# Row sums of squares and index-key transposes moved from TensorE to 16-bit-plane DMA transposes staged in `o`

A Trainium2 kernel in raw Bass, reviewed for correctness before it was run.

## The reference

~~~python
import math
import jax, jax.numpy as jnp
from jax import lax
import numpy as np
D_MODEL = 2048
BATCH = 1
SEQ = 256
DEPTH = 1
CHUNK = 64
D_MIX = D_MODEL
HEAD_DIM = 128
D_A = D_MIX // 2
D_B = D_MIX - D_A
H_A = D_A // HEAD_DIM
H_B = D_B // HEAD_DIM
LEFT_CHUNKS = 8
BAND = (LEFT_CHUNKS + 1) * CHUNK
MAX_REL = 128
IDX_H = 16
IDX_D = 64
TOPK_MAX = 256
Q_BLOCK = 128
EPS = 1e-6
SPLIT_SIZES = [D_A, D_A, D_A, D_A, D_B, D_B, D_B, D_B, IDX_H * IDX_D, IDX_D, IDX_H]
D_IN = sum(SPLIT_SIZES)
kernel_name = "hybrid_chunked_relpos_dsa_block"
def rms_norm(x, g):
    xf = x.astype(jnp.float32)
    y = xf * lax.rsqrt(jnp.mean(xf * xf, axis=-1, keepdims=True) + EPS)
    return (y * g.astype(jnp.float32)).astype(x.dtype)
def alibi_slopes(n_heads):
    return jnp.asarray([2.0 ** (-8.0 * (h + 1) / n_heads) for h in range(n_heads)], dtype=jnp.float32)
def chunked_relpos_attention(q, k, v, rel_bias):
    B, T, H, Dh = q.shape
    nc = T // CHUNK
    pad = LEFT_CHUNKS * CHUNK
    qc = q.reshape(B, nc, CHUNK, H, Dh)
    kp = jnp.pad(k, ((0, 0), (pad, 0), (0, 0), (0, 0)))
    vp = jnp.pad(v, ((0, 0), (pad, 0), (0, 0), (0, 0)))
    band = jnp.arange(nc)[:, None] * CHUNK + jnp.arange(BAND)[None, :]
    kb = kp[:, band]
    vb = vp[:, band]
    key_pos = band - pad
    q_pos = jnp.arange(T).reshape(nc, CHUNK)
    valid = key_pos >= 0
    rel = jnp.clip(q_pos[:, :, None] - key_pos[:, None, :], -MAX_REL, MAX_REL) + MAX_REL
    bias = rel_bias.astype(jnp.float32)[:, rel]
    s = jnp.einsum('bcqhd,bckhd->bhcqk', qc, kb).astype(jnp.float32) * (Dh ** -0.5) + bias[None]
    s = jnp.where(valid[None, None, :, None, :], s, -jnp.inf)
    p = jax.nn.softmax(s, axis=-1).astype(v.dtype)
    o = jnp.einsum('bhcqk,bckhd->bcqhd', p, vb)
    return o.reshape(B, T, H, Dh)
def dsa_sparse_attention(q, k, v, q_idx, k_idx, w_idx, slopes):
    B, T, H, Dh = q.shape
    top = min(TOPK_MAX, T // 4)
    nb = T // Q_BLOCK
    key_chunk = jnp.arange(T) // CHUNK
    idx_scale = (IDX_H ** -0.5) * (IDX_D ** -0.5)
    gather = jax.vmap(lambda arr, ii: arr[ii])
    def block(i):
        start = i * Q_BLOCK
        qb = lax.dynamic_slice_in_dim(q, start, Q_BLOCK, axis=1)
        qib = lax.dynamic_slice_in_dim(q_idx, start, Q_BLOCK, axis=1)
        wib = lax.dynamic_slice_in_dim(w_idx, start, Q_BLOCK, axis=1)
        q_pos = start + jnp.arange(Q_BLOCK)
        logits = jnp.einsum('bqhd,bsd->bqhs', qib, k_idx).astype(jnp.float32)
        score = jnp.einsum('bqh,bqhs->bqs', wib.astype(jnp.float32) * idx_scale, jax.nn.relu(logits))
        admissible = key_chunk[None, :] <= (q_pos // CHUNK)[:, None]
        score = jnp.where(admissible[None], score, -jnp.inf)
        sel_score, sel = lax.top_k(score, top)
        sel_valid = jnp.isfinite(sel_score)
        kg = gather(k, sel)
        vg = gather(v, sel)
        s = jnp.einsum('bqhd,bqjhd->bhqj', qb, kg).astype(jnp.float32) * (Dh ** -0.5)
        dist = jnp.abs(q_pos[None, :, None] - sel).astype(jnp.float32)
        s = s - slopes[None, :, None, None] * dist[:, None]
        s = jnp.where(sel_valid[:, None], s, -jnp.inf)
        p = jax.nn.softmax(s, axis=-1).astype(v.dtype)
        return jnp.einsum('bhqj,bqjhd->bqhd', p, vg)
    out = lax.map(block, jnp.arange(nb))
    return jnp.transpose(out, (1, 0, 2, 3, 4)).reshape(B, T, H, Dh)
def setup_inputs(seed: int = 0) -> dict:
    key = jax.random.key(seed)
    kx, kg, kin, krb, kout, kf = jax.random.split(key, 6)
    x = jax.random.normal(kx, (BATCH, SEQ, D_MODEL), jnp.float32)
    norm_gain = 1.0 + 0.01 * jax.random.normal(kg, (DEPTH, D_MODEL), jnp.float32)
    w_in = jax.random.normal(kin, (DEPTH, D_MODEL, D_IN), jnp.float32) * (D_MODEL ** -0.5)
    rel_bias = 0.5 * jax.random.normal(krb, (DEPTH, H_A, 2 * MAX_REL + 1), jnp.float32)
    w_out = jax.random.normal(kout, (DEPTH, D_MIX, D_MODEL), jnp.float32) * (D_MIX ** -0.5)
    final_gain = 1.0 + 0.01 * jax.random.normal(kf, (D_MODEL,), jnp.float32)
    return {"x": x, "norm_gain": norm_gain, "w_in": w_in, "rel_bias": rel_bias,
            "w_out": w_out, "final_gain": final_gain}
def reference(x, norm_gain, w_in, rel_bias, w_out, final_gain):
    B, T, _ = x.shape
    offsets = [int(o) for o in np.cumsum(SPLIT_SIZES)[:-1]]
    slopes = alibi_slopes(H_B)
    for l in range(DEPTH):
        h = rms_norm(x, norm_gain[l])
        proj = jnp.einsum('btd,de->bte', h, w_in[l])
        qa, ka, va, ga, qb, kb, vb, gb, qi, ki, wi = jnp.split(proj, offsets, axis=-1)
        heads = lambda t, n: t.reshape(B, T, n, HEAD_DIM)
        out_a = chunked_relpos_attention(heads(qa, H_A), heads(ka, H_A), heads(va, H_A), rel_bias[l])
        out_b = dsa_sparse_attention(heads(qb, H_B), heads(kb, H_B), heads(vb, H_B),
                                     qi.reshape(B, T, IDX_H, IDX_D), ki, wi, slopes)
        ya = out_a.reshape(B, T, D_A) * jax.nn.silu(ga)
        yb = out_b.reshape(B, T, D_B) * jax.nn.silu(gb)
        y = jnp.concatenate([ya, yb], axis=-1)
        x = x + jnp.einsum('bte,ed->btd', y, w_out[l])
    return rms_norm(x, final_gain)
_drawn_inputs = setup_inputs
def setup_inputs(seed=0):
    import zlib
    import numpy as np
    out = dict(_drawn_inputs(seed))
    spreads = {}
    factors = {}
    for name, (base, spread) in spreads.items():
        noise = np.random.default_rng([zlib.crc32(name.encode()), seed]).standard_normal(out[name].shape)
        drawn = base * np.exp(spread * noise) if base else spread * noise
        out[name] = __import__('jax').numpy.asarray(drawn.astype(out[name].dtype))
    for name, factor in factors.items():
        out[name] = (out[name] * factor).astype(out[name].dtype)
    return out
~~~

## The kernel before

This version passed the check below.

Parts that the change does not touch are left out, as marked.

~~~python
import concourse.bass as bass
from concourse import mybir
from contextlib import ExitStack
P = 128
D = 2048
T = 256
TM = T // P
KT = D // P
CB = 512
HD = 128
HEADS = 8
CHUNK = 64
MAX_REL = 128
IDX_H, IDX_D = 16, 64
TOP = 64
EPS = 1e-6
NARROW = IDX_D + IDX_H
WIDE = CB + NARROW
WIDE_STEP = 640
PART = CB // 2
REST = WIDE - PART
V_REST = CB - PART
QT = T - CHUNK
assert TOP == CHUNK
QK_SCALE = HD ** -0.5
IDX_SCALE = IDX_H ** -0.5 * IDX_D ** -0.5
BIG = 1e30
MASKED = -1e30
NOT_ADMITTED = -1e38
TAKEN = -3e38
G_TOKENS = 4
G_WIDE, G_QI, G_INDEX, G_VB, G_VA, G_QKA, G_GATE, G_OUT, G_END = 1, 2, 3, 8, 9, 10, 14, 18, 22
ROW_VB, VA_FIRST, ROW_VA = 6, 8, 9
UK = 2
UNITS = KT // UK
RING = 4
PAIRED = 4
HALVED = 2
PLAIN, BROAD = 0, 1
STARTS = ([(kind, u) for u in range(PAIRED) for kind in (PLAIN, BROAD)] +
          [(kind, u) for kind in (PLAIN, BROAD) for u in range(PAIRED, UNITS)])
PLAIN_END = STARTS.index((PLAIN, UNITS - 1)) + 1
SQUARES = {PLAIN_END - 4: (0, 1), PLAIN_END - 3: (2, 3), PLAIN_END - 2: (4, 5), PLAIN_END - 1: (6,), PLAIN_END: (7,)}
def hybrid_block(nc, xT, x, norm_gain, w_blocks, w_narrow, rel_bias, wo_blocks, final_gain, out):
# ... lines 45 to 47 left out
    ALU = mybir.AluOpType
    ACT = mybir.ActivationFunctionType
    AX = mybir.AxisListType
    ds = bass.ds
    with ExitStack() as ctx:
        def sb(name, shape, dt=f32):
            return ctx.enter_context(nc.sbuf_tensor(name, shape, dt))
        def pb(name, shape):
            return ctx.enter_context(nc.psum_tensor(name, shape, f32))
        def sem(name):
            return ctx.enter_context(nc.semaphore(name))
# ... lines 59 to 86 left out
        top1 = sb("top1", [P, 8])
        top0 = sb("top0", [P, 8])
        carrier = sb("carrier", [P, 1])
        dist = sb("dist", [P, T])
        dist1 = sb("dist1", [P, T])
        dist0 = sb("dist0", [P, P])
        bias = sb("bias", [P, HEADS, T])
        bias_ext = sb("bias_ext", [HEADS, 3 * P])
        neg_slope = sb("neg_slope", [P, HEADS])
        ones_mat = sb("ones_mat", [P, P])
        rk = sb("rk", [P, T])
        q_rate = sb("q_rate", [P, TM])
        q_unit = sb("q_unit", [P, TM])
        idx_rate = sb("idx_rate", [P, TM])
        w_early = sb("w_early", [P, IDX_H])
        i_half = sb("i_half", [P, P])
        ones = sb("ones", [P, 1])
        probs = sb("probs", [P, 2, P + T])
        p0, p1 = probs[:, :, 0:P], probs[:, :, P:P + T]
        pT0, pT1 = probs_T[:, :, 0:T], probs_T[:, :, T:T + P]
        neg_max = sb("neg_max", [P, 2, 2])
        neg_top = sb("neg_top", [P, 2, 2])
        p_sum = sb("p_sum", [P, 2, 2])
        p_inv = sb("p_inv", [P, 2, 2])
        t_gate = sb("t_gate", [P, TM, CB])
        relu1 = t_gate[:, 0, :].rearrange("p (h t) -> p h t", h=2)
        relu0 = t_gate[:, 1, 0:2 * P].rearrange("p (h t) -> p h t", h=2)
        z = sb("z", [P, TM, CB])
        gate = z[:, :, :].rearrange("p h (f t) -> p h f t", f=2)
        ident = sb("ident", [P, P])
        gain = sb("gain", [P, KT])
        fgain = sb("fgain", [P, D])
        ssq = sb("ssq", [P, TM])
        rstd = sb("rstd", [P, TM])
        zsq = sb("zsq", [P, TM, 4])
        zpart = sb("zpart", [P, TM])
        zrstd = sb("zrstd", [P, TM])
        xT_land = qk[:, :, :].rearrange("p c t -> p (c t)").rearrange("p (k t) -> p k t", k=KT)
        acc = pb("acc", [P, 4 * CB])
# ... lines 126 to 144 left out
        cleared = sem("cleared")
        patterned = sem("patterned")
        a0_done = sem("a0_done")
        ahi_done = sem("ahi_done")
        alo_done = sem("alo_done")
        half_hi = sem("half_hi")
        half_lo = sem("half_lo")
        squared = sem("squared")
        summed = sem("summed")
        diag_step = sem("diag_step")
        ssq_made = sem("ssq_made")
        std_done = sem("std_done")
        rstd_done = sem("rstd_done")
        w_scaled = sem("w_scaled")
        kit_done = sem("kit_done")
        aux_read = [sem(f"aux{i}_read") for i in range(4)]
        v_hi_done = sem("v_hi_done")
        acc_out = [sem("acc0_out"), sem("acc1_out")]
        feat_out = sem("feat_out")
        low_out = sem("low_out")
        rated = sem("rated")
        raw_max = sem("raw_max")
        q_staged = sem("q_staged")
        qk_rest = sem("qk_rest")
# ... lines 169 to 213 left out
        vector_scaled = sem("vector_scaled")
        proj_out = sem("proj_out")
        proj_split = sem("proj_split")
        proj_turned = sem("proj_turned")
        proj_joined = sem("proj_joined")
        ext_dram = nc.dram_tensor("ext_dram", (HEADS, 3 * P), f32, kind="Internal").ap()
        AUX0_INDEX, AUX0_PAIRS = 1, 9
        AUX1_INDEX, AUX1_PAIRS = 1, 5
        N_LATE, N_GATE, N_END = 4, 8, 12
        AUX3_PAIRS = 1
        HALF = CHUNK
        def flat(t):
            return t.rearrange("p a b -> p (a b)")
        v0_hi_flat, v0_lo_flat, v1_flat = (flat(t[:, :, :]) for t in (v0_hi, v0_lo, v1))
        o_flat = o[:, :, :, :].rearrange("p b m c -> p (b m c)")
        x_square = o_flat.rearrange("p (u c) -> p u c", u=UNITS)
        x_sum = x_square[:, 0, :]
        v_half = x_square[:, 3, :].rearrange("p (m c) -> p m c", m=TM)
        bias_back = o_flat[:, D:2 * D].rearrange("p (h k) -> p h k", h=HEADS)
        w_hi4 = hi_slots[:, :, 0:UK * CB].rearrange("p r (k c) -> p r k c", k=2 * UK)
        w_lo4 = lo_slots[:, :, 0:UK * CB].rearrange("p r (k c) -> p r k c", k=2 * UK)
        raw_wide = raw_slots[:, :, :].rearrange("p r (k c) -> p r k c", k=UK)
        hi_wide, lo_wide = (t[:, :, :].rearrange("p r (k c) -> p r k c", k=UK) for t in (hi_slots, lo_slots))
        nhi_flat, nlo_flat = parts_hi[:, :], parts_lo[:, :]
        ki_hi, ki_both = nhi_flat[:, 0:2 * T], nhi_flat[:, 4 * T:5 * T]
        qi_twice = (nhi_flat[:, 2 * T:2 * T + 2 * QT], nlo_flat[:, 0:2 * QT])
        qi_lo = nlo_flat[:, 2 * T:2 * T + 2 * QT]
        rows = (slice(0, IDX_D), slice(IDX_D, P))
# ... lines 242 to 244 left out
        WORDS = 2 * (P + T)
        planes = flat(qiT[:, :, :]).bitcast(u16)[:, 0:2 * WORDS].rearrange("p (s n) -> p s n", s=2)
        planes_T = flat(qiT[:, :, :]).bitcast(u16)[:, 2 * WORDS:4 * WORDS].rearrange("p (s n) -> p s n", s=2)
        def halves(words):
            return flat(words[:, :, :]).bitcast(u16).rearrange("p (n s) -> p s n", s=2)
        PROJ_WORDS = 4 * T
# ... lines 251 to 268 left out
        VECTOR_PARTS = ((0, slice(0, D // 2)), (0, slice(D // 2, D)), (1, slice(0, CB)), (1, slice(CB, 2 * CB)),
                        (1, slice(2 * CB, 1408)))
        SCALAR_PART = slice(1408, D)
        V_COLUMNS = (slice(0, PART), slice(PART, CB))
        block = ctx.enter_context(nc.Block())
        @block.sync
        def _(sp):
            def load(u, src):
                sp.dma_start(w_raw[:, u % RING, :], src).then_inc(w_landed[u % RING], 16)
            def load_features(u, rows):
                half, j = u // 4, u % 4
                c = (j % 2) * CB + half * T
                sp.dma_start(w_raw[:, u % RING, :].rearrange("p (q c) -> p q c", q=4),
                             rows[:, 4 * (j // 2):4 * (j // 2) + 4, c:c + T]).then_inc(w_landed[u % RING], 16)
            def load_narrow(p, u):
                sp.dma_start(raw_wide[:, p % RING, :, CB:WIDE],
                             w_narrow[:, u * UK * NARROW:(u + 1) * UK * NARROW].rearrange("p (k c) -> p k c", k=UK)
                             ).then_inc(nw_landed[p % RING], 16)
            def load_xT(u):
                k = slice(UK * u, UK * u + UK)
                sp.dma_start(xT_land[:, k, :], xT[:, k, :]).then_inc(xT_landed[u], 16)
            for u in range(HALVED):
                for kk in range(UK):
                    c = slice(kk * CB, kk * CB + CB)
                    landed = half_landed if kk == 0 else w_landed
                    if u == 0 and kk == 1:
                        sp.dma_start(xT_land[:, 1, :], xT[:, 1, :]).then_inc(xT_landed[0], 16)
                    sp.dma_start(w_raw[:, 2 * u, c], w_blocks[VA_FIRST, u, :, c]).then_inc(landed[2 * u], 16)
                    if kk == 0:
                        load_narrow(2 * u + 1, u)
                    sp.dma_start(raw_wide[:, 2 * u + 1, kk, 0:CB],
                                 w_blocks[ROW_VB, u, :, c]).then_inc(landed[2 * u + 1], 16)
                load_xT(u + 1)
            for p, (kind, u) in enumerate(STARTS):
                if p >= 2 * HALVED:
                    sp.wait_ge(lo_done, p - RING + 1)
                    if kind == PLAIN:
                        load(p, w_blocks[VA_FIRST, u, :, :])
                        if u + 1 < UNITS:
                            load_xT(u + 1)
                    else:
                        load_narrow(p, u)
                        sp.dma_start(raw_wide[:, p % RING, :, 0:CB],
                                     w_blocks[ROW_VB, u, :, :].rearrange("p (k c) -> p k c", k=UK)
                                     ).then_inc(w_landed[p % RING], 16)
            def turn_planes(pair):
                sp.wait_ge(planes_made, pair + 1)
                sp.dma_start_transpose(flat(planes_T).rearrange("p (t q) -> p t q", q=P),
                                       flat(planes)).then_inc(planes_turned, 16)
            def feature_block(g, row):
                for u in range(UNITS):
                    sp.wait_ge(lo_done, g * UNITS + (u - RING + 1))
                    load_features(u, w_blocks[ds(row, 1), :, :, :].rearrange("o u p c -> p (o u) c"))
            def token_block(g, row, pair=None, n=None):
                for u in range(UNITS):
                    sp.wait_ge(lo_done, g * UNITS + (u - RING + 1))
                    load(u, w_blocks[ds(row, 1), u, :, :].rearrange("o p c -> (o p) c"))
                    if u == 2 and pair is not None:
                        turn_planes(pair)
                    if u == 6 and n is not None:
                        turn_projection(n)
            def turn_projection(n):
                sp.wait_ge(proj_split, n + 1)
                source, turned = proj_planes(n)
                sp.dma_start_transpose(flat(turned).rearrange("p (t q) -> p t q", q=P),
                                       flat(source)).then_inc(proj_turned, 16)
            with sp.Fori(G_QI, G_TOKENS) as g:
                feature_block(g, g - G_QI)
            for g in range(G_TOKENS, G_VA):
                token_block(g, g - G_QI if g < G_VB else ROW_VB + 1, n=g - G_TOKENS - 1 if g > G_TOKENS else None)
            token_block(G_VA, ROW_VA)
            token_block(G_QKA, G_QKA)
            for pair in range(HEADS - 1):
                g = pair + G_QKA + 1
                token_block(g, g, pair, pair + N_LATE)
            def out_unit(g, u):
                sp.wait_ge(lo_done, g * UNITS + (u - RING + 1))
                load(u, wo_blocks[ds(g - G_OUT, 1), u, :, :].rearrange("o p c -> (o p) c"))
            for u in range(UNITS):
# ... lines 348 to 353 left out
                for u in range(UNITS):
                    out_unit(g, u)
            for n, (m, c) in enumerate(VECTOR_PARTS):
                sp.wait_ge(vector_scaled, n + 1)
                sp.dma_start(out[m * P:m * P + P, c], z_gain[:, m, c]).then_inc(out_landed, 16)
            sp.wait_ge(out_landed, 16 * (len(VECTOR_PARTS) + 1))
        @block.gpsimd
        def _(pool):
            pool.dma_start(gain[:, :], norm_gain).then_inc(gain_landed, 16)
            nc.gpsimd.memset(ident[:, :], 0.0).then_inc(cleared, 1)
            nc.gpsimd.memset(ones[:, :], 1.0).then_inc(cleared, 1)
            nc.gpsimd.memset(ones_mat[:, :], 1.0).then_inc(cleared, 1)
            for h in range(HEADS):
                nc.gpsimd.memset(neg_slope[:, h:h + 1], -(2.0 ** (-8.0 * (h + 1) / HEADS))).then_inc(cleared, 1)
            pool.wait_ge(cleared, 3 + HEADS)
            nc.gpsimd.affine_select(out=ident[:, :], in_=ident[:, :], compare_op=ALU.not_equal, fill=1.0,
                                    base=0, pattern=[[-1, P]], channel_multiplier=1).then_inc(patterned, 1)
            nc.gpsimd.iota(dist[:, :], pattern=[[-1, T]], base=P, channel_multiplier=1,
                           allow_small_or_imprecise_dtypes=True).then_inc(patterned, 1)
            pool.wait_ge(xT_landed[UNITS - 1], 16)
            pool.dma_start(bias_ext[:, 0:2 * MAX_REL + 1], rel_bias).then_inc(row_landed, 16)
            pool.wait_ge(ext_ready, 1)
            pool.dma_start(ext_dram, bias_ext[:, :]).then_inc(ext_stored, 16)
            def split_q(i):
                pool.wait_ge(feat_out, i + 1)
                for h in range(2):
                    nc.gpsimd.tensor_tensor(qi_twice[h][rows[h], :], qiT[rows[h], i, :],
                                            ones[rows[h], :].broadcast_to((IDX_D, 2 * QT)),
                                            ALU.mult).then_inc(qhi_done, 1)
                for h in range(2):
                    pool.wait_ge(qhi_done, 2 * i + h + 1)
                    pool.dma_start(qi_twice[h][rows[1 - h], :], qi_twice[h][rows[h], :]).then_inc(qi_doubled, 16)
                for h in range(2):
                    nc.gpsimd.tensor_tensor(qi_lo[rows[h], :], qiT[rows[h], i, :],
                                            qi_twice[h][rows[h], :].bitcast(f32), ALU.subtract).then_inc(qnow_ready, 1)
            split_q(0)
            pool.wait_ge(ext_stored, 16)
            pool.wait_ge(summed, UNITS)
            windows = bass.AP(tensor=ext_dram.tensor, offset=ext_dram.offset + 1,
                              ap=[[1, P], [3 * P, HEADS], [1, T]])
            pool.dma_start(bias_back, windows).then_inc(bias_landed, 16)
            for i in range(1, 4):
                pool.wait_ge(iscored0, i)
                split_q(i)
            pool.dma_start(fgain[:, :], final_gain.partition_broadcast(P)).then_inc(fgain_landed, 16)
            def split_projection(n):
                pool.wait_ge(proj_out, n + 1)
                nc.gpsimd.tensor_copy(proj_planes(n)[0], halves(z)).then_inc(proj_split, 1)
                pool.wait_ge(proj_split, n + 1)
            pool.wait_ge(qnow_ready, 8)
            def join_late(n):
                pool.wait_ge(proj_turned, 16 * n + 16)
                nc.gpsimd.tensor_copy(proj_home(n), proj_planes(n)[1].rearrange("p s (c n) -> p s c n", c=2)
                                      ).then_inc(proj_joined, 1)
# ... lines 408 to 417 left out
        def _(pe):
# ... lines 419 to 512 left out
            for p, (kind, u) in enumerate(STARTS):
                if p >= 2 * HALVED:
                    pe.wait_ge(alo_done, UK * u + UK)
                    pe.wait_ge(lo_done, p + 1)
                    for k in range(UK * u, UK * u + UK):
                        if kind == PLAIN:
                            plain_pass(p, k, a_hi, hi_slots)
                            plain_pass(p, k, a_hi, lo_slots)
                            last = plain_pass(p, k, a_lo, hi_slots, stop=(k == KT - 1))
                        else:
                            last = broad_tile(p, k)
                    last.then_inc(mm_done, 1)
                if p == PLAIN_END:
                    pe.wait_ge(cleared, 3 + HEADS)
                    pe.wait_ge(summed, UNITS)
                    nc.tensor.matmul(aux[2][:, 0:T], ones_mat[:, :], x_sum[:, 0:T], start=True,
                                     stop=True).then_inc(ssq_made, 1)
            both_out(1)
            for u in range(UNITS):
                if u == 4:
                    both_out(2)
                feature_unit(G_QI, u, CHUNK)
                if u == 5:
                    pe.wait_ge(patterned, 1)
                    pe.wait_ge(aux_read[1], 1)
                    for m in range(TM):
                        last = nc.tensor.transpose(aux[0][:, m * P:m * P + P], ki_nat[:, m, :], ident[:, :])
                    last.then_inc(kit_done, 1)
            def index_late(i, c):
                pe.wait_ge(klo_done, 1)
                pe.wait_ge(kboth_done, 1)
                pe.wait_ge(qnow_ready, 2 * i + 2)
                pe.wait_ge(qi_doubled, 32 * i + 32)
                pe.wait_ge(aux_read[0], 2 * i + (AUX0_INDEX + c))
                t1 = slice(P + c * P, P + c * P + P)
                nc.tensor.matmul(aux[0][:, :], qi_lo[:, t1], ki_hi, start=True, stop=False)
                for h in range(2):
# ... lines 550 to 552 left out
            def index_early(i):
                pe.wait_ge(aux_read[1], i + AUX1_INDEX)
                early = [t[:, 0:P] for t in (qi_lo, *qi_twice)]
                nc.tensor.matmul(aux[1][:, 0:2 * P], early[0], ki_hi.rearrange("p (h t) -> p h t", h=2)[:, :, 0:P],
# ... lines 557 to 574 left out
            for i in range(1, 4):
# ... lines 576 to 578 left out
                else:
                    pe.wait_ge(proj_out, g - G_TOKENS - 1)
                for u in range(UNITS):
                    unit(g, u)
# ... lines 583 to 587 left out
            with pe.Fori(G_VB - 1, G_VA + 1) as g:
                pe.wait_ge(proj_out, g - (G_TOKENS + 1))
                for u in range(UNITS):
                    unit(g, u)
            def score_pair(pair, k_chunk):
                pe.wait_ge(q_staged, pair + 1)
                pe.wait_ge(aux_read[0], pair + AUX0_PAIRS)
                pe.wait_ge(aux_read[1], AUX1_PAIRS)
                if pair > 0:
                    pe.wait_ge(biased, pair)
# ... lines 598 to 600 left out
                    nc.tensor.matmul(late, q_hi[:, h, :], k_hi[:, h, :], start=True, stop=False)
                    nc.tensor.matmul(late, q_hi[:, h, :], k_lo[:, h, :], start=False, stop=False)
                    nc.tensor.matmul(late, q_lo[:, h, :], k_hi[:, h, :], start=False, stop=True)
                for h in range(2):
                    last = nc.tensor.matmul(aux[1][:, h * P:h * P + P], q_early[:, h, :],
                                            flat(qk[:, ds(k_chunk, 1), h * T:h * T + P]), start=True, stop=True)
                last.then_inc(scored, 1)
            def value_pair(pair):
                pe.wait_ge(pt_lo_done, pair + 1)
                pe.wait_ge(aux_read[3], pair + AUX3_PAIRS)
                heads = [slice(2 * pair * HD + h * HD, 2 * pair * HD + (h + 1) * HD) for h in range(2)]
                for h, c in enumerate(heads):
                    nc.tensor.matmul(aux[3][:, h * T + P:h * T + T], v1_flat[:, c], pT1[:, h, :],
                                     start=(h == 0), stop=False, skip_group_check=True)
                for h, c in enumerate(heads):
                    dst = aux[3][:, h * T:h * T + T]
                    rows_hi, rows_lo = pT_hi[:, h * T:h * T + T], pT_lo[:, h * T:h * T + T]
                    nc.tensor.matmul(dst, v0_hi_flat[:, c], rows_hi, start=False, stop=False, skip_group_check=True)
                    nc.tensor.matmul(dst, v0_lo_flat[:, c], rows_hi, start=False, stop=False, skip_group_check=True)
# ... lines 620 to 660 left out
        def _(act):
# ... lines 662 to 690 left out
            for u in range(HALVED):
                for kk in range(UK):
# ... lines 693 to 698 left out
                    if k > 0:
                        a_part(k)
                    act.wait_ge(landed[2 * u], 16)
                    nc.scalar.activation(w_hi[:, 2 * u, kk, :], w_raw[:, 2 * u, kk * CB:kk * CB + CB],
                                         ACT.Copy).then_inc((half_hi, hi_done)[kk], 1)
                    if kk == 0:
                        act.wait_ge(nw_landed[2 * u + 1], 16)
                    act.wait_ge(landed[2 * u + 1], 16)
                    nc.scalar.activation(hi_wide[:, 2 * u + 1, kk, 0:WIDE], raw_wide[:, 2 * u + 1, kk, :],
                                         ACT.Copy).then_inc((half_hi, hi_done)[kk], 1)
# ... lines 709 to 715 left out
                        for k in range(UK * u, UK * u + UK):
                            a_part(k)
                        split_hi(0, p)
                    else:
                        split_hi_wide(p)
                    for v in SQUARES.get(p, ()):
                        square_x(v)
                if p == len(STARTS) - 2:
                    nc.scalar.preload_act_table(ACT.Sqrt)
            act.wait_ge(aux_read[3], 1)
            nc.scalar.activation(rstd[:, :], ssq[:, :], ACT.Sqrt).then_inc(std_done, 1)
            act.wait_ge(rstd_done, 1)
            act.wait_ge(mm_done, PLAIN_END)
            nc.scalar.activation(v0_hi_flat[:, 2 * CB:3 * CB], acc[:, 0:CB], ACT.Copy,
                                 scale=rstd[:, 0:1]).then_inc(v_hi_done, 1)
            nc.scalar.preload_act_table(ACT.Exp)
            for c in range(4):
                split_hi(G_QI, c)
            act.wait_ge(mm_done, G_WIDE * UNITS + UNITS)
            act.wait_ge(halves_added, 1)
            for c, src in zip(V_COLUMNS, (acc[:, 2 * CB:2 * CB + PART], aux[0][:, 0:V_REST])):
                last = nc.scalar.activation(v0_hi_flat[:, c], src, ACT.Copy, scale=rstd[:, 0:1])
            last.then_inc(v_hi_done, 1)
            for c in range(4, 8):
                split_hi(G_QI, c)
                if c == 6:
                    features_low(G_QI, 0, QT)
            split_hi(G_QI, 8)
            split_hi(G_QI, 9)
            act.wait_ge(aux_read[0], 1)
            nc.scalar.activation(ki_hi, flat(ki_bd[:, :, :]), ACT.Copy).then_inc(khi_done, 1)
            nc.scalar.activation(ki_both[rows[0], :], ki_bd[rows[0], 0, :], ACT.Copy).then_inc(kboth_done, 1)
            split_hi(G_QI, 10)
            split_hi(G_QI, 11)
            features_low(G_QI, 1, QT)
            split_hi(G_QI, 12)
            split_hi(G_QI, 13)
            def late_relu(i, c):
                act.wait_ge(iscored, 2 * i + (c + 1))
                act.wait_ge(isum_done, 2 * i + (c + 1))
                nc.scalar.activation(flat(relu1[:, :, :]), aux[0][:, :], ACT.Relu).then_inc(aux_read[0], 1)
            def early_relu(i):
                act.wait_ge(iscored0, i + 1)
                act.wait_ge(isum0_done, i + 1)
                nc.scalar.activation(flat(relu0[:, :, :]), aux[1][:, 0:2 * P], ACT.Relu).then_inc(aux_read[1], 1)
            def projection_out(g):
                act.wait_ge(mm_done, g * UNITS + UNITS)
# ... lines 763 to 936 left out
        def _(dve):
# ... lines 938 to 989 left out
            def add_square(u):
                dve.wait_ge(squared, u + 1)
                if u > 1:
                    dve.wait_ge(summed, u - 1)
                nc.vector.tensor_tensor(x_sum, x_sum, x_square[:, u, :], ALU.add).then_inc(summed, 1)
            for p, (kind, u) in enumerate(STARTS):
                if p >= 2 * HALVED:
# ... lines 997 to 1000 left out
                    else:
                        split_lo_wide(p)
                    for v in SQUARES.get(p - 1, ()):
                        if v > 0:
                            add_square(v)
                    if p == PLAIN_END + 1:
                        dve.wait_ge(summed, UNITS - 1)
                        nc.vector.tensor_tensor(x_sum[:, 0:T], x_sum[:, 0:T], x_sum[:, T:2 * T],
                                                ALU.add).then_inc(summed, 1)
            nc.vector.memset(iscore1[:, :], 0.0).then_inc(isum_done, 1)
            nc.vector.memset(iscore0[:, :], 0.0).then_inc(isum0_done, 1)
            dve.wait_ge(patterned, 2)
            nc.vector.scalar_tensor_tensor(dist[:, :], dist[:, :], -1.0, dist[:, :], ALU.mult,
                                           ALU.max).then_inc(pen_step, 1)
            dve.wait_ge(ssq_made, 1)
            nc.vector.tensor_scalar(rk[:, :], aux[2][:, 0:T], 1.0 / D, EPS, ALU.mult, ALU.add).then_inc(aux_read[2], 1)
            dve.wait_ge(aux_read[2], 1)
            own = dist1[:, :].rearrange("p (m t) -> p m t", m=TM)
            nc.vector.tensor_tensor(own, rk[:, :].rearrange("p (m t) -> p m t", m=TM),
                                    ident[:, :].unsqueeze(1).broadcast_to((P, TM, P)), ALU.mult).then_inc(diag_step, 1)
            dve.wait_ge(diag_step, 1)
            nc.vector.tensor_reduce(ssq[:, :], own, AX.X, ALU.add).then_inc(aux_read[3], 1)
            dve.wait_ge(std_done, 1)
            nc.vector.reciprocal(rstd[:, :], rstd[:, :]).then_inc(rstd_done, 1)
            dve.wait_ge(rstd_done, 1)
            nc.vector.tensor_scalar(q_rate[:, :], rstd[:, :], QK_SCALE, None, ALU.mult).then_inc(rated, 1)
            nc.vector.scalar_tensor_tensor(idx_rate[:, :], rstd[:, :], IDX_SCALE, rstd[:, :], ALU.mult,
                                           ALU.mult).then_inc(rated, 1)
            dve.wait_ge(rated, 2)
            nc.vector.reciprocal(q_unit[:, :], q_rate[:, :]).then_inc(rated, 1)
            dve.wait_ge(mm_done, PLAIN_END)
            block_out(0, 1, slice(2 * CB, 3 * CB))
            dve.wait_ge(row_landed, 16)
            last_bias = bias_ext[:, 2 * MAX_REL:2 * MAX_REL + 1]
            nc.vector.tensor_copy(bias_ext[:, 2 * MAX_REL + 1:3 * P],
                                  last_bias.broadcast_to((HEADS, P - 1))).then_inc(ext_ready, 1)
            for c in range(4):
                split_lo(G_QI, c)
# ... lines 1039 to 1042 left out
            for m in range(TM):
                bank = (TM + m) * CB
                dve.wait_ge(half_moved, m + 1)
                nc.vector.tensor_tensor(acc[:, bank:bank + PART], acc[:, bank:bank + PART], v_half[:, m, :],
                                        ALU.add).then_inc(halves_added, 1)
            dve.wait_ge(halves_added, 2)
            nc.vector.tensor_scalar(v1_flat[:, V_COLUMNS[0]], acc[:, 3 * CB:3 * CB + PART], rstd[:, 1:2], None,
# ... lines 1050 to 1056 left out
                                           v0_hi_flat[:, V_COLUMNS[1]].bitcast(f32), ALU.mult, ALU.subtract)
            split_lo(G_QI, 4)
            nc.vector.tensor_scalar(w_early[:, :], aux[0][:, V_REST + IDX_D:REST], idx_rate[:, 0:1], None,
                                    ALU.mult).then_inc(w_scaled, 1)
            nc.vector.tensor_scalar(w_idx1[:, :], aux[1][:, V_REST + IDX_D:REST], idx_rate[:, 1:2], None, ALU.mult)
            for m in range(TM):
                for h in range(2):
                    last = nc.vector.tensor_scalar(ki_nat[:, m, h * IDX_D:(h + 1) * IDX_D],
                                                   aux[m][:, V_REST:V_REST + IDX_D], rstd[:, m:m + 1], None, ALU.mult)
            last.then_inc(aux_read[1], 1)
            dve.wait_ge(w_scaled, 1)
            for f in range(2):
                nc.vector.tensor_copy(w_idx0[rows[f], :, :],
                                      w_early[CHUNK:P, :].rearrange("p (i f h) -> p i f h", i=4, f=2)[:, :, f, :])
            for c in range(5, 8):
                split_lo(G_QI, c)
                if c == 6:
                    queries_out(G_QI, 0, 0)
            split_lo(G_QI, 8)
            split_lo(G_QI, 9)
            dve.wait_ge(kit_done, 1)
            dve.wait_ge(zeroed, 3)
            nc.vector.tensor_copy(ki_bd[0:IDX_D, 0, :], aux[0][0:IDX_D, 0:T])
            nc.vector.tensor_copy(ki_bd[IDX_D:P, 1, :], aux[0][IDX_D:P, 0:T]).then_inc(aux_read[0], 1)
            split_lo(G_QI, 10)
            split_lo(G_QI, 11)
            queries_out(G_QI, 1, 1)
            dve.wait_ge(khi_done, 1)
            nc.vector.tensor_tensor(ki_both[rows[1], :], ki_bd[rows[1], 1, :], ki_hi[rows[1], T:2 * T].bitcast(f32),
                                    ALU.subtract).then_inc(klo_done, 1)
            split_lo(G_QI, 12)
            split_lo(G_QI, 13)
            def split_projection(n):
                dve.wait_ge(proj_out, n + 1)
                nc.vector.tensor_copy(proj_planes(n)[0], halves(z)).then_inc(proj_split, 1)
            for i in range(4):
                g = i + G_INDEX
# ... lines 1094 to 1098 left out
                def late_sum(c):
                    dve.wait_ge(aux_read[0], 2 * i + (AUX0_INDEX + c + 1))
                    dve.wait_ge(isum_done, 2 * i + (c + 1))
                    for h in range(2):
# ... lines 1103 to 1105 left out
                        nc.vector.scalar_tensor_tensor(
                            iscore1[:, :], relu1[:, h, :], w_idx1[:, head:head + 1], iscore1[:, :],
                            ALU.mult, ALU.add).then_inc((isum_step, isum_done)[h], 1)
                def early_sum():
                    dve.wait_ge(aux_read[1], i + (AUX1_INDEX + 1))
                    dve.wait_ge(isum0_done, i + 1)
                    for h in range(2):
# ... lines 1113 to 1177 left out
            for h in (0, HEADS // 2):
                nc.vector.tensor_copy(bias[:, h:h + HEADS // 2, :],
                                      bias_back[:, h:h + HEADS // 2, ::-1]).then_inc(bias_turned, 1)
            dve.wait_ge(bias_turned, 2)
            nc.vector.memset(bias[0:HALF, :, T - CHUNK:T], MASKED).then_inc(bias_masked, 1)
# ... lines 1183 to 1196 left out
            dve.wait_ge(pen_step, 3)
            nc.vector.tensor_tensor(dist1[:, :], dist1[:, :], dist[:, :], ALU.add).then_inc(pen_step, 1)
            nc.vector.tensor_tensor(dist0[:, :], dist0[:, :], dist[:, P:T], ALU.add).then_inc(pen_step, 1)
            dve.wait_ge(pen_step, 5)
            dve.wait_ge(rated, 3)
            for d, m in ((dist1, 1), (dist0, 0)):
                nc.vector.tensor_scalar(d[:, :], d[:, :], q_unit[:, m:m + 1], None, ALU.mult).then_inc(pen_step, 1)
            dve.wait_ge(bias_masked, 1)
            dve.wait_ge(pen_step, 7)
            dve.wait_ge(cleared, 3 + HEADS)
            def maxima(pair, rated_max):
                for t, p in enumerate((p1, p0)):
                    if t == 0:
                        dve.wait_ge(aux_read[0], pair + (AUX0_PAIRS + 1))
                    else:
                        dve.wait_ge(biased, pair + 1)
                    last = nc.vector.tensor_reduce(neg_max[:, t, :], p[:, :, :], AX.X, ALU.max, negate=True)
                    if rated_max:
                        last.then_inc(raw_max, 1)
# ... lines 1216 to 1219 left out
            def bias_b(pair):
# ... lines 1221 to 1223 left out
                for t, (p, d, bank, n) in enumerate(((p1, dist1, aux[0], T), (p0, dist0, aux[1], P))):
                    for h in range(2):
                        last = nc.vector.scalar_tensor_tensor(p[:, h, :], d[:, :], neg_slope[:, ds(2 * pair + h, 1)],
                                                              bank[:, h * n:h * n + n], ALU.mult, ALU.add)
                    last.then_inc(aux_read[0] if t == 0 else biased, 1)
            def bias_a(i):
                pair = i + 4
                dve.wait_ge(scored, pair + 1)
                dve.wait_ge(planes_made, pair)
                nc.vector.scalar_tensor_tensor(p1[:, :, :], aux[0][:, :].rearrange("p (h k) -> p h k", h=2),
                                               q_rate[:, 1:2], bias[:, ds(2 * i, 2), :], ALU.mult,
                                               ALU.add).then_inc(aux_read[0], 1)
                nc.vector.scalar_tensor_tensor(p0[:, :, :], aux[1][:, 0:2 * P].rearrange("p (h k) -> p h k", h=2),
                                               q_rate[:, 0:1], bias[:, ds(2 * i, 2), P:T], ALU.mult,
                                               ALU.add).then_inc(biased, 1)
            def normalise(pair):
                dve.wait_ge(exp_done, pair + 1)
                nc.vector.reciprocal(flat(p_inv[:, :, :]), flat(p_sum[:, :, :])).then_inc(inv_done, 1)
                dve.wait_ge(inv_done, pair + 1)
                for t, p in enumerate((p1, p0)):
# ... lines 1244 to 1347 left out
_OFFSETS = {"qa": 0, "ka": 1024, "va": 2048, "ga": 3072, "qb": 4096, "kb": 5120, "vb": 6144, "gb": 7168, "qi": 8192}
_STREAM = ["qi", "qb", "kb", "vb", "va", "qa", "ka", "gb", "ga"]
def kernel(x, norm_gain, w_in, rel_bias, w_out, final_gain):
# ... lines 1351 to 1371 left out
    args = [nc.dram_tensor(name, a.shape, mybir.dt.from_np(a.dtype), kind="ExternalInput").ap()
            for name, a in arrays.items()]
    out = nc.dram_tensor("out", (T, D), mybir.dt.float32, kind="ExternalOutput").ap()
# ... lines 1375 to 1378 left out
~~~

## The change

The change takes the ones-matrix matmul for the RMS statistic and the identity transposes of the index keys off TensorE. Each fp32 block is split into two u16 planes on VectorE, turned by `dma_start_transpose` on the sync queue, and rejoined by a strided copy. This removes `ones_mat`, `ident`, `rk` and the PSUM round trips. The staging planes reuse columns of `o`, which is still scratch at that stage.

~~~diff
--- before.py
+++ after.py
@@ -92,10 +92,8 @@
         dist0 = sb("dist0", [P, P])
         bias = sb("bias", [P, HEADS, T])
         bias_ext = sb("bias_ext", [HEADS, 3 * P])
         neg_slope = sb("neg_slope", [P, HEADS])
-        ones_mat = sb("ones_mat", [P, P])
-        rk = sb("rk", [P, T])
         q_rate = sb("q_rate", [P, TM])
         q_unit = sb("q_unit", [P, TM])
         idx_rate = sb("idx_rate", [P, TM])
         w_early = sb("w_early", [P, IDX_H])
@@ -112,9 +110,8 @@
         relu1 = t_gate[:, 0, :].rearrange("p (h t) -> p h t", h=2)
         relu0 = t_gate[:, 1, 0:2 * P].rearrange("p (h t) -> p h t", h=2)
         z = sb("z", [P, TM, CB])
         gate = z[:, :, :].rearrange("p h (f t) -> p h f t", f=2)
-        ident = sb("ident", [P, P])
         gain = sb("gain", [P, KT])
         fgain = sb("fgain", [P, D])
         ssq = sb("ssq", [P, TM])
         rstd = sb("rstd", [P, TM])
@@ -150,14 +147,19 @@
         half_hi = sem("half_hi")
         half_lo = sem("half_lo")
         squared = sem("squared")
         summed = sem("summed")
-        diag_step = sem("diag_step")
+        sums_split = sem("sums_split")
+        sums_turned = sem("sums_turned")
+        sums_joined = sem("sums_joined")
+        ssq_step = sem("ssq_step")
         ssq_made = sem("ssq_made")
+        keys_split = sem("keys_split")
+        keys_turned = sem("keys_turned")
+        keys_made = sem("keys_made")
         std_done = sem("std_done")
         rstd_done = sem("rstd_done")
         w_scaled = sem("w_scaled")
-        kit_done = sem("kit_done")
         aux_read = [sem(f"aux{i}_read") for i in range(4)]
         v_hi_done = sem("v_hi_done")
         acc_out = [sem("acc0_out"), sem("acc1_out")]
         feat_out = sem("feat_out")
@@ -219,17 +221,22 @@
         ext_dram = nc.dram_tensor("ext_dram", (HEADS, 3 * P), f32, kind="Internal").ap()
         AUX0_INDEX, AUX0_PAIRS = 1, 9
         AUX1_INDEX, AUX1_PAIRS = 1, 5
         N_LATE, N_GATE, N_END = 4, 8, 12
-        AUX3_PAIRS = 1
+        AUX3_PAIRS = 0
         HALF = CHUNK
         def flat(t):
             return t.rearrange("p a b -> p (a b)")
         v0_hi_flat, v0_lo_flat, v1_flat = (flat(t[:, :, :]) for t in (v0_hi, v0_lo, v1))
         o_flat = o[:, :, :, :].rearrange("p b m c -> p (b m c)")
         x_square = o_flat.rearrange("p (u c) -> p u c", u=UNITS)
         x_sum = x_square[:, 0, :]
         v_half = x_square[:, 3, :].rearrange("p (m c) -> p m c", m=TM)
+        def small(n):
+            return o_flat[:, 2 * CB + n * T:2 * CB + n * T + T]
+        sum_planes, sum_planes_T, key_planes, key_planes_T = (
+            small(n).bitcast(u16).rearrange("p (s n) -> p s n", s=2) for n in (0, 1, 3, 4))
+        sum_words = small(2)
         bias_back = o_flat[:, D:2 * D].rearrange("p (h k) -> p h k", h=HEADS)
         w_hi4 = hi_slots[:, :, 0:UK * CB].rearrange("p r (k c) -> p r k c", k=2 * UK)
         w_lo4 = lo_slots[:, :, 0:UK * CB].rearrange("p r (k c) -> p r k c", k=2 * UK)
         raw_wide = raw_slots[:, :, :].rearrange("p r (k c) -> p r k c", k=UK)
@@ -314,12 +321,17 @@
             def turn_planes(pair):
                 sp.wait_ge(planes_made, pair + 1)
                 sp.dma_start_transpose(flat(planes_T).rearrange("p (t q) -> p t q", q=P),
                                        flat(planes)).then_inc(planes_turned, 16)
-            def feature_block(g, row):
+            def turn_small(source, turned, split, landed):
+                sp.wait_ge(split, 1)
+                sp.dma_start_transpose(flat(turned).rearrange("p (t q) -> p t q", q=P), flat(source)).then_inc(landed, 16)
+            def feature_block(g, row, *turns):
                 for u in range(UNITS):
                     sp.wait_ge(lo_done, g * UNITS + (u - RING + 1))
                     load_features(u, w_blocks[ds(row, 1), :, :, :].rearrange("o u p c -> p (o u) c"))
+                    if u == 0:
+                        turn_small(*turns)
             def token_block(g, row, pair=None, n=None):
                 for u in range(UNITS):
                     sp.wait_ge(lo_done, g * UNITS + (u - RING + 1))
                     load(u, w_blocks[ds(row, 1), u, :, :].rearrange("o p c -> (o p) c"))
@@ -331,10 +343,10 @@
                 sp.wait_ge(proj_split, n + 1)
                 source, turned = proj_planes(n)
                 sp.dma_start_transpose(flat(turned).rearrange("p (t q) -> p t q", q=P),
                                        flat(source)).then_inc(proj_turned, 16)
-            with sp.Fori(G_QI, G_TOKENS) as g:
-                feature_block(g, g - G_QI)
+            feature_block(G_QI, 0, sum_planes, sum_planes_T, sums_split, sums_turned)
+            feature_block(G_INDEX, 1, key_planes, key_planes_T, keys_split, keys_turned)
             for g in range(G_TOKENS, G_VA):
                 token_block(g, g - G_QI if g < G_VB else ROW_VB + 1, n=g - G_TOKENS - 1 if g > G_TOKENS else None)
             token_block(G_VA, ROW_VA)
             token_block(G_QKA, G_QKA)
@@ -359,16 +371,11 @@
             sp.wait_ge(out_landed, 16 * (len(VECTOR_PARTS) + 1))
         @block.gpsimd
         def _(pool):
             pool.dma_start(gain[:, :], norm_gain).then_inc(gain_landed, 16)
-            nc.gpsimd.memset(ident[:, :], 0.0).then_inc(cleared, 1)
             nc.gpsimd.memset(ones[:, :], 1.0).then_inc(cleared, 1)
-            nc.gpsimd.memset(ones_mat[:, :], 1.0).then_inc(cleared, 1)
             for h in range(HEADS):
                 nc.gpsimd.memset(neg_slope[:, h:h + 1], -(2.0 ** (-8.0 * (h + 1) / HEADS))).then_inc(cleared, 1)
-            pool.wait_ge(cleared, 3 + HEADS)
-            nc.gpsimd.affine_select(out=ident[:, :], in_=ident[:, :], compare_op=ALU.not_equal, fill=1.0,
-                                    base=0, pattern=[[-1, P]], channel_multiplier=1).then_inc(patterned, 1)
             nc.gpsimd.iota(dist[:, :], pattern=[[-1, T]], base=P, channel_multiplier=1,
                            allow_small_or_imprecise_dtypes=True).then_inc(patterned, 1)
             pool.wait_ge(xT_landed[UNITS - 1], 16)
             pool.dma_start(bias_ext[:, 0:2 * MAX_REL + 1], rel_bias).then_inc(row_landed, 16)
@@ -521,24 +528,13 @@
                             last = plain_pass(p, k, a_lo, hi_slots, stop=(k == KT - 1))
                         else:
                             last = broad_tile(p, k)
                     last.then_inc(mm_done, 1)
-                if p == PLAIN_END:
-                    pe.wait_ge(cleared, 3 + HEADS)
-                    pe.wait_ge(summed, UNITS)
-                    nc.tensor.matmul(aux[2][:, 0:T], ones_mat[:, :], x_sum[:, 0:T], start=True,
-                                     stop=True).then_inc(ssq_made, 1)
             both_out(1)
             for u in range(UNITS):
                 if u == 4:
                     both_out(2)
                 feature_unit(G_QI, u, CHUNK)
-                if u == 5:
-                    pe.wait_ge(patterned, 1)
-                    pe.wait_ge(aux_read[1], 1)
-                    for m in range(TM):
-                        last = nc.tensor.transpose(aux[0][:, m * P:m * P + P], ki_nat[:, m, :], ident[:, :])
-                    last.then_inc(kit_done, 1)
             def index_late(i, c):
                 pe.wait_ge(klo_done, 1)
                 pe.wait_ge(kboth_done, 1)
                 pe.wait_ge(qnow_ready, 2 * i + 2)
@@ -606,9 +602,10 @@
                                             flat(qk[:, ds(k_chunk, 1), h * T:h * T + P]), start=True, stop=True)
                 last.then_inc(scored, 1)
             def value_pair(pair):
                 pe.wait_ge(pt_lo_done, pair + 1)
-                pe.wait_ge(aux_read[3], pair + AUX3_PAIRS)
+                if pair > 0:
+                    pe.wait_ge(aux_read[3], pair + AUX3_PAIRS)
                 heads = [slice(2 * pair * HD + h * HD, 2 * pair * HD + (h + 1) * HD) for h in range(2)]
                 for h, c in enumerate(heads):
                     nc.tensor.matmul(aux[3][:, h * T + P:h * T + T], v1_flat[:, c], pT1[:, h, :],
                                      start=(h == 0), stop=False, skip_group_check=True)
@@ -721,9 +718,9 @@
                     for v in SQUARES.get(p, ()):
                         square_x(v)
                 if p == len(STARTS) - 2:
                     nc.scalar.preload_act_table(ACT.Sqrt)
-            act.wait_ge(aux_read[3], 1)
+            act.wait_ge(ssq_made, 1)
             nc.scalar.activation(rstd[:, :], ssq[:, :], ACT.Sqrt).then_inc(std_done, 1)
             act.wait_ge(rstd_done, 1)
             act.wait_ge(mm_done, PLAIN_END)
             nc.scalar.activation(v0_hi_flat[:, 2 * CB:3 * CB], acc[:, 0:CB], ACT.Copy,
@@ -741,9 +738,9 @@
                 if c == 6:
                     features_low(G_QI, 0, QT)
             split_hi(G_QI, 8)
             split_hi(G_QI, 9)
-            act.wait_ge(aux_read[0], 1)
+            act.wait_ge(keys_made, 1)
             nc.scalar.activation(ki_hi, flat(ki_bd[:, :, :]), ACT.Copy).then_inc(khi_done, 1)
             nc.scalar.activation(ki_both[rows[0], :], ki_bd[rows[0], 0, :], ACT.Copy).then_inc(kboth_done, 1)
             split_hi(G_QI, 10)
             split_hi(G_QI, 11)
@@ -1006,21 +1003,24 @@
                     if p == PLAIN_END + 1:
                         dve.wait_ge(summed, UNITS - 1)
                         nc.vector.tensor_tensor(x_sum[:, 0:T], x_sum[:, 0:T], x_sum[:, T:2 * T],
                                                 ALU.add).then_inc(summed, 1)
+                        dve.wait_ge(summed, UNITS)
+                        nc.vector.tensor_copy(sum_planes, x_sum[:, 0:T].bitcast(u16).rearrange("p (n s) -> p s n", s=2)
+                                              ).then_inc(sums_split, 1)
             nc.vector.memset(iscore1[:, :], 0.0).then_inc(isum_done, 1)
             nc.vector.memset(iscore0[:, :], 0.0).then_inc(isum0_done, 1)
-            dve.wait_ge(patterned, 2)
+            dve.wait_ge(patterned, 1)
             nc.vector.scalar_tensor_tensor(dist[:, :], dist[:, :], -1.0, dist[:, :], ALU.mult,
                                            ALU.max).then_inc(pen_step, 1)
-            dve.wait_ge(ssq_made, 1)
-            nc.vector.tensor_scalar(rk[:, :], aux[2][:, 0:T], 1.0 / D, EPS, ALU.mult, ALU.add).then_inc(aux_read[2], 1)
-            dve.wait_ge(aux_read[2], 1)
-            own = dist1[:, :].rearrange("p (m t) -> p m t", m=TM)
-            nc.vector.tensor_tensor(own, rk[:, :].rearrange("p (m t) -> p m t", m=TM),
-                                    ident[:, :].unsqueeze(1).broadcast_to((P, TM, P)), ALU.mult).then_inc(diag_step, 1)
-            dve.wait_ge(diag_step, 1)
-            nc.vector.tensor_reduce(ssq[:, :], own, AX.X, ALU.add).then_inc(aux_read[3], 1)
+            dve.wait_ge(sums_turned, 16)
+            nc.vector.tensor_copy(sum_words.bitcast(u16).rearrange("p (n s) -> p s n", s=2),
+                                  sum_planes_T).then_inc(sums_joined, 1)
+            dve.wait_ge(sums_joined, 1)
+            nc.vector.tensor_reduce(ssq[:, :], sum_words.rearrange("p (m q) -> p m q", m=TM), AX.X,
+                                    ALU.add).then_inc(ssq_step, 1)
+            dve.wait_ge(ssq_step, 1)
+            nc.vector.tensor_scalar(ssq[:, :], ssq[:, :], 1.0 / D, EPS, ALU.mult, ALU.add).then_inc(ssq_made, 1)
             dve.wait_ge(std_done, 1)
             nc.vector.reciprocal(rstd[:, :], rstd[:, :]).then_inc(rstd_done, 1)
             dve.wait_ge(rstd_done, 1)
             nc.vector.tensor_scalar(q_rate[:, :], rstd[:, :], QK_SCALE, None, ALU.mult).then_inc(rated, 1)
@@ -1062,9 +1062,12 @@
             for m in range(TM):
                 for h in range(2):
                     last = nc.vector.tensor_scalar(ki_nat[:, m, h * IDX_D:(h + 1) * IDX_D],
                                                    aux[m][:, V_REST:V_REST + IDX_D], rstd[:, m:m + 1], None, ALU.mult)
-            last.then_inc(aux_read[1], 1)
+                last.then_inc(aux_read[m], 1)
+            for m in range(TM):
+                dve.wait_ge(aux_read[m], 1)
+            nc.vector.tensor_copy(key_planes, halves(ki_nat)).then_inc(keys_split, 1)
             dve.wait_ge(w_scaled, 1)
             for f in range(2):
                 nc.vector.tensor_copy(w_idx0[rows[f], :, :],
                                       w_early[CHUNK:P, :].rearrange("p (i f h) -> p i f h", i=4, f=2)[:, :, f, :])
@@ -1073,12 +1076,14 @@
                 if c == 6:
                     queries_out(G_QI, 0, 0)
             split_lo(G_QI, 8)
             split_lo(G_QI, 9)
-            dve.wait_ge(kit_done, 1)
+            dve.wait_ge(keys_turned, 16)
             dve.wait_ge(zeroed, 3)
-            nc.vector.tensor_copy(ki_bd[0:IDX_D, 0, :], aux[0][0:IDX_D, 0:T])
-            nc.vector.tensor_copy(ki_bd[IDX_D:P, 1, :], aux[0][IDX_D:P, 0:T]).then_inc(aux_read[0], 1)
+            for h in range(2):
+                last = nc.vector.tensor_copy(ki_bd[rows[h], h, :].bitcast(u16).rearrange("p (n s) -> p s n", s=2),
+                                             key_planes_T[rows[h], :, :])
+            last.then_inc(keys_made, 1)
             split_lo(G_QI, 10)
             split_lo(G_QI, 11)
             queries_out(G_QI, 1, 1)
             dve.wait_ge(khi_done, 1)
@@ -1202,9 +1207,9 @@
             for d, m in ((dist1, 1), (dist0, 0)):
                 nc.vector.tensor_scalar(d[:, :], d[:, :], q_unit[:, m:m + 1], None, ALU.mult).then_inc(pen_step, 1)
             dve.wait_ge(bias_masked, 1)
             dve.wait_ge(pen_step, 7)
-            dve.wait_ge(cleared, 3 + HEADS)
+            dve.wait_ge(cleared, 1 + HEADS)
             def maxima(pair, rated_max):
                 for t, p in enumerate((p1, p0)):
                     if t == 0:
                         dve.wait_ge(aux_read[0], pair + (AUX0_PAIRS + 1))
~~~

## The check

The check is the build for the chip, then a run in the instruction-level simulator with its race detector on. The run must end, and the outputs must be finite and agree with the reference within bounds. The ways it can end:

A. it passes
B. a data race: two accesses to the same memory (SBUF, PSUM or DRAM) that nothing orders, a PSUM bank conflict among them
C. a semaphore race: a wait that different increments can meet, or an increment or clear that is not ordered with a wait and can change what the wait sees
D. deadlock or hang: instructions wait on each other for ever, whether the build finds the cycle, the simulator stops, or the run times out
E. NaN or inf turns up in an output or on the way
F. wrong values: finite, but they differ from the reference by more than the check allows
G. a read of memory that was never written or still holds another tile's data, or an access out of bounds
H. the build refuses the kernel: no space, an operand or instruction that the hardware rules do not allow, or a check of the builder such as low-precision accumulation
I. the chip stops the program with an error

## The review, before the run

**Layout of the new scratch (least trusted).** `o_flat` is 4096 words wide, because `x_square` splits it into 8 units of 512. `small(n)` starts at `2 * CB + n * T`, so the pieces are:
- `small(0)`: 1024–1279, `sum_planes`
- `small(1)`: 1280–1535, `sum_planes_T`
- `small(2)`: 1536–1791, `sum_words`
- `small(3)`: 1792–2047, `key_planes`
- `small(4)`: 2048–2303, `key_planes_T`

`bias_back = o_flat[:, D:2 * D]` starts at column 2048. So `key_planes_T` is exactly `bias_back[:, 0, :]`, the landing place of head 0's bias windows.

Writers and readers of those columns:
- The sync queue writes them with the key transpose, after `keys_split`.
- VectorE reads them after `dve.wait_ge(keys_turned, 16)`, which follows `split_lo(G_QI, 9)`.
- The GpSimd queue writes them with `pool.dma_start(bias_back, windows)`.

Before that last DMA, GpSimd waits for `feat_out >= 1` and its own `qhi_done` inside `split_q(0)`, then `ext_stored` and `summed >= UNITS`. `summed` and `ext_stored` are complete much earlier. The first `feat_out` should come from `queries_out(G_QI, 0, 0)` at `c == 6` (its body is hidden). That is after `keys_split`, but before VectorE waits for `keys_turned` and before `keys_made`.

GpSimd therefore never learns that the transpose has landed or that `ki_bd` has been filled. The two DMA writes are unordered, and so are the bias write and VectorE's read. Separate issuing queues give no order; the Trainium skill's "DMA: Bandwidth & Descriptors" page leaves only the completion semaphore.

The timing is also close. VectorE has units 7, 8 and 9 to split, while GpSimd has four tensor ops and two DMA issues. The old `summed` wait protected `x_square[:, 4:8]`, but it does not cover this new tenant.

**Sum planes: safe.** `x_square[:, 2]` and `[:, 3]` have been read once `dve.wait_ge(summed, UNITS)` passes. Adds 1 to 7 give seven increments and the final fold gives the eighth. `PLAIN_END` is 12, so the split happens at p = 13. `sum_words` is consumed before `ssq_made`, ahead of the `v_half` phase. `key_planes` overwrites `v_half[:, 1]` only after `dve.wait_ge(halves_added, 2)`.

**Transpose indices: safe.** A [128, 512] u16 source becomes [128, 4, 128] with block t = (half, m). Hence `sum_words[p, m*128+q]` holds `x_sum[q, m*128+p]`, and reducing over q gives token sums. The key join gives `ki_bd[f, h, token]` with matching start partitions 0 and 64. Values up to 65535 are exact through an fp32 datapath.

**Sync queue progress: safe.**
- The sum turn sits after the G_QI unit 0 load (`lo_done >= 13`). `sums_split` needs p = 13, and every STARTS load is already issued.
- The key turn follows the G_INDEX unit 0 load (`lo_done >= 21`, unit 4 of G_QI). `keys_split` comes right after that unit, and units 5 to 8 are already loaded.
- All transposes stay on one queue.

**Semaphore counts.** `aux_read[0]` and `aux_read[1]` still receive one increment each before indexing, so `AUX0_INDEX` and `AUX1_INDEX` hold. `aux_read[3]` loses its early increment and `AUX3_PAIRS` becomes 0, with pair 0 unguarded. `aux_read[2]` now has no visible increment; a hidden wait on it would hang, but no visible code waits on it.

**Removed GpSimd wait: safe.** `ones` is memset before the iota. The iota's `patterned` is awaited by VectorE before `ext_ready`, which GpSimd awaits before `split_q(0)`. `cleared` totals 9, which matches `1 + HEADS`.

**Numerics: safe.** The scale and EPS move after the reduction, giving the same statistic.

Chances: A 7%, B 81%, C 1%, D 4%, E 1%, F 3%, G 1%, H 2%, I 0%.

Forecast: B

## The result

The version failed with a data race.

~~~text
RaceCondition: Single-core race (core 0)
WRITE(o) without proper synchronization with prior op WRITE(o) that updates keys_turned to 16, but this WRITE only waited on keys_turned >= 0. Both are SDMA packets (numbered per (queue, engine) ring, over the whole run, in the order their producers registered them): prior is packets on HWDGE queue of SP (qSPDynamicHW) engines 0,1,2,3,4,5,6,7,8,9,10,11,12,13,14,15 (#46 on engine 0); current is packets on SWDGE queue 0 (qPoolDynamic) engines 0,1,2,3,4,5,6,7,8,9,10,11,12,13,14,15 (#5 on engine 0): different DMA queues, and nothing but a waited semaphore orders packets across queues. Remedy: wait [cut]
Prior Instruction I-121 :  SP DmaTransposeAnt wait:S[keys_split]>=1 out=[dt.uint16@o_set+4096:[[8192, 128], [128, 4], [1, 128]]] in=[dt.uint16@o_set+3584:[[8192, 128], [1, 512]]] tile_src_rows=16 tile_src_cols=128  update:S[keys_turned]+=16
Current Instruction I-528 :  PL DMACopy wait:S[summed]>=8 out=[dt.float32@o_set+2048:[[4096, 128], [256, 8], [1, 256]]] in=[dt.float32@ext_dram_set+1:[[1, 128], [384, 8], [1, 256]]] queue=qPoolDynamic mode=Copy oob_is_err=True cce_op=AluOpType.bypass single_packet=False ant_dge_precooked=False  update:S[bias_landed]+=16
~~~

## The repair

A later version passed the same check. Against the failing version:

~~~diff
--- before.py
+++ after.py
@@ -224,21 +224,21 @@
         N_LATE, N_GATE, N_END = 4, 8, 12
         AUX3_PAIRS = 0
         HALF = CHUNK
         def flat(t):
             return t.rearrange("p a b -> p (a b)")
         v0_hi_flat, v0_lo_flat, v1_flat = (flat(t[:, :, :]) for t in (v0_hi, v0_lo, v1))
         o_flat = o[:, :, :, :].rearrange("p b m c -> p (b m c)")
         x_square = o_flat.rearrange("p (u c) -> p u c", u=UNITS)
         x_sum = x_square[:, 0, :]
-        v_half = x_square[:, 3, :].rearrange("p (m c) -> p m c", m=TM)
+        v_half = z[:, :, 0:PART]
         def small(n):
-            return o_flat[:, 2 * CB + n * T:2 * CB + n * T + T]
+            return o_flat[:, CB + n * T:CB + n * T + T]
         sum_planes, sum_planes_T, key_planes, key_planes_T = (
             small(n).bitcast(u16).rearrange("p (s n) -> p s n", s=2) for n in (0, 1, 3, 4))
         sum_words = small(2)
         bias_back = o_flat[:, D:2 * D].rearrange("p (h k) -> p h k", h=HEADS)
         w_hi4 = hi_slots[:, :, 0:UK * CB].rearrange("p r (k c) -> p r k c", k=2 * UK)
         w_lo4 = lo_slots[:, :, 0:UK * CB].rearrange("p r (k c) -> p r k c", k=2 * UK)
         raw_wide = raw_slots[:, :, :].rearrange("p r (k c) -> p r k c", k=UK)
         hi_wide, lo_wide = (t[:, :, :].rearrange("p r (k c) -> p r k c", k=UK) for t in (hi_slots, lo_slots))
         nhi_flat, nlo_flat = parts_hi[:, :], parts_lo[:, :]
~~~

## Why

**The fault is an overlap in `o`.** `small(n)` starts at word `2 * CB + n * T`, so with `CB` = 512 and `T` = 256, `small(4)` covers words 2048 to 2303 of each partition. That region is `key_planes_T`. `bias_back = o_flat[:, D:2 * D]` covers words 2048 to 4095, and its first 256 words are head 0's row. The key transpose therefore lands exactly on head 0's bias windows.

The tool's addresses agree:
- I-121, the SP transpose, writes `dt.uint16@o_set+4096` as 4 × 128 elements. That is 512 u16, or words 2048 to 2303. Its input at u16 offset 3584 is word 1792, which is `key_planes`.
- I-528, the Pool copy, writes `dt.float32@o_set+2048` as `[256, 8]` by `[1, 256]`. That is words 2048 to 4095, which is `pool.dma_start(bias_back, windows)`.

**Nothing orders the two.** The transpose waits for `keys_split` and raises `keys_turned`. The only visible wait on `keys_turned` is VectorE's `dve.wait_ge(keys_turned, 16)`, and VectorE then raises `keys_made`, which ScalarE awaits.

GpSimd reaches the bias copy through `split_q(0)`, `ext_stored` and `pool.wait_ge(summed, UNITS)`. `summed` reaches 8 in the start phase, long before the key transpose. The message states that this write "only waited on keys_turned >= 0". The two packets belong to different DMA queues, so issue order gives no guarantee.

The `summed` wait was enough before the change, because the only earlier users of words 2048 to 4095 visible above are `x_square[:, 4:8]`. The change placed a later user there and left the wait as it was.

The same overlap leaves a second pair unordered: the bias write against VectorE's read of `key_planes_T`. The tool stopped at the write pair.

**The repair.** The line that removes the fault is `return o_flat[:, CB + n * T:CB + n * T + T]`. The five pieces now cover words 512 to 1791:
- `sum_planes` 512–767
- `sum_planes_T` 768–1023
- `sum_words` 1024–1279
- `key_planes` 1280–1535
- `key_planes_T` 1536–1791

All lie below 2048, so `bias_back` shares no byte with them. This is a cure, since it removes both the write pair and the read pair without any timing assumption. The new places hold `x_square[:, 1]` to the first half of `x_square[:, 3]`. VectorE has finished reading those when `dve.wait_ge(summed, UNITS)` passes.

The line `v_half = z[:, :, 0:PART]` does not touch the pair in the message. Had `v_half` stayed in `x_square[:, 3]`, `key_planes_T` would now fall on `v_half[:, 0]`. The visible code orders that reuse: VectorE waits for `halves_added` 2 before `keys_split`, and SP waits for `keys_split`. The writer of `v_half` is in lines left out, and neither half of the repair was run alone, so whether the move is needed is not settled.

**An alternative (not run).** GpSimd could wait for `keys_made` before the bias copy. Waiting only for `keys_turned` would leave VectorE's read open.

The evidence does not show which write would land last, nor which instruction raises the first `feat_out`. The message does show that GpSimd's wait on it carries no order after `keys_turned`, as it would if that increment came after VectorE's wait on `keys_turned`.

## On a chip

The fault could also do harm on a chip: the Trainium skill's "DMA: Bandwidth & Descriptors" page says that the ordering a kernel author has between two DMAs is a waited completion semaphore. If the transpose landed last, head 0's bias would hold key planes; if the bias landed after the transpose but before VectorE's rejoin had read the planes, the index keys would be wrong. In both cases the reader would take the other tensor's bits, and nothing in the printed code would report it. How often the timing would allow it was not run.

## The review in hindsight

The forecast was right, for the reason the tool gave. The deciding step was turning every `small(n)` into word ranges and comparing them with the other views of `o_flat`. That gave "`key_planes_T` is exactly `bias_back[:, 0, :]`", and the message's offsets 4096 (u16) and 2048 (float32) name the same word.

The second step was to list what GpSimd had waited for before `pool.dma_start(bias_back, windows)` and find that neither `keys_turned` nor `keys_made` was among the waits. The review also noticed that the old `summed` wait protected only the earlier tenant, and that VectorE's read was exposed as well as the transpose's write.

The placing of the first `feat_out` at `queries_out(G_QI, 0, 0)` was inference from a hidden body and was marked so. The conclusion did depend on the first `feat_out` being raised before VectorE waits for `keys_turned`; raised by VectorE after that wait, it would have ordered GpSimd behind the transpose. The message's "only waited on keys_turned >= 0" confirms that no such order exists.

## What to carry to other kernels

When a change puts new scratch into a buffer that several views already share, write each view as a start and end in one unit and compare every pair, including views used by another engine's DMA. For each overlap, check that the later writer waits on something that follows the new tenant's last write and last read; a wait kept from the old layout was chosen for the old tenant and has to be checked again for the new one. Two DMAs on different queues that touch the same bytes, at least one of them writing, get no order from issue order, however far apart they stand in the code; a waited completion semaphore between them gives it.
